# A change to a kernel

A Trainium2 kernel in Tile. Each change is traced through the code before it is run; then its result is given, and at the end why.

## The inputs

From the reference program:

~~~python
D_MODEL = 1024
BATCH = 1
SEQ = 512
DEPTH = 1
CTX_LEN = 256
GRID_W = 64
D_CONV = D_MODEL
CONV_WIDTH = 3
GLA_HEADS = 4
GLA_DK = D_MODEL // (2 * GLA_HEADS)
GLA_DV = D_MODEL // GLA_HEADS
GLA_RANK = 16
GLA_TAU = 16.0
GLA_CHUNK = 64
QK_DIM = GLA_HEADS * GLA_DK
V_DIM = GLA_HEADS * GLA_DV
D_FF = 4 * D_MODEL
N_MOD = 6
RMS_EPS = 1e-6
IN_SPLITS = (D_CONV, D_CONV, D_CONV, QK_DIM, QK_DIM, V_DIM, V_DIM, GLA_RANK, GLA_RANK, D_MODEL, D_MODEL)
N_IN = sum(IN_SPLITS)
kernel_name = "hybrid_shortconv_gla_prefix_dit_block"
_drawn_inputs = setup_inputs
def setup_inputs(seed: int = 0) -> dict:
    key = jax.random.key(seed)
    ks = jax.random.split(key, 24)
    nrm = jax.random.normal
    f32 = jnp.float32
    d = D_MODEL
    return {
        "x": nrm(ks[0], (BATCH, SEQ, d), f32),
        "c": nrm(ks[1], (BATCH, d), f32),
        "ctx": nrm(ks[2], (BATCH, CTX_LEN, d), f32),
        "c_ctx": nrm(ks[3], (d,), f32),
        "w_ada": nrm(ks[4], (DEPTH, d, N_MOD * d), f32) * (0.5 * d ** -0.5),
        "b_ada": nrm(ks[5], (DEPTH, N_MOD * d), f32) * 0.01,
        "g_norm1": 1.0 + 0.01 * nrm(ks[6], (DEPTH, d), f32),
        "w_in": nrm(ks[7], (DEPTH, d, N_IN), f32) * d ** -0.5,
        "b_in": nrm(ks[8], (DEPTH, N_IN), f32) * 0.01,
        "conv_w": nrm(ks[9], (DEPTH, CONV_WIDTH, D_CONV), f32) * CONV_WIDTH ** -0.5,
        "w_conv_out": nrm(ks[10], (DEPTH, D_CONV, d), f32) * D_CONV ** -0.5,
        "w_a2_f": nrm(ks[11], (DEPTH, GLA_RANK, QK_DIM), f32) * GLA_RANK ** -0.5,
        "b_a_f": 1.0 + 0.1 * nrm(ks[12], (DEPTH, QK_DIM), f32),
        "w_a2_b": nrm(ks[13], (DEPTH, GLA_RANK, QK_DIM), f32) * GLA_RANK ** -0.5,
        "b_a_b": 1.0 + 0.1 * nrm(ks[14], (DEPTH, QK_DIM), f32),
        "g_gla_norm": 1.0 + 0.01 * nrm(ks[15], (DEPTH, V_DIM), f32),
        "w_gla_out": nrm(ks[16], (DEPTH, V_DIM, d), f32) * V_DIM ** -0.5,
        "w_o": nrm(ks[17], (DEPTH, d, d), f32) * d ** -0.5,
        "g_norm2": 1.0 + 0.01 * nrm(ks[18], (DEPTH, d), f32),
        "w_up": nrm(ks[19], (DEPTH, d, D_FF), f32) * d ** -0.5,
        "w_down": nrm(ks[20], (DEPTH, D_FF, d), f32) * D_FF ** -0.5,
        "g_final": 1.0 + 0.01 * nrm(ks[21], (d,), f32),
    }
def setup_inputs(seed=0):
    import zlib
    import numpy as np
    out = dict(_drawn_inputs(seed))
    spreads = {}
    factors = {'ctx': 17.419,
     'c_ctx': 25.816,
     'b_ada': 3.232,
     'g_norm1': 21.391,
     'b_in': 23.159,
     'w_a2_f': 5.052,
     'b_a_f': 200.0,
     'w_a2_b': 3.294,
     'b_a_b': 179.631,
     'g_gla_norm': 200.0,
     'g_norm2': 200.0,
     'g_final': 158.323}
    for name, (base, spread) in spreads.items():
        noise = np.random.default_rng([zlib.crc32(name.encode()), seed]).standard_normal(out[name].shape)
        drawn = base * np.exp(spread * noise) if base else spread * noise
        out[name] = __import__('jax').numpy.asarray(drawn.astype(out[name].dtype))
    for name, factor in factors.items():
        out[name] = (out[name] * factor).astype(out[name].dtype)
    return out
~~~

## The kernel

This version passes the check below. Parts that the changes do not touch are left out, as marked.

~~~python
from contextlib import ExitStack
import concourse.bass as bass
import concourse.tile as tile
from concourse import mybir
from concourse._compat import with_exitstack
from concourse.masks import make_identity
F32 = mybir.dt.float32
F32R = mybir.dt.float32r
BF16 = mybir.dt.bfloat16
I32 = mybir.dt.int32
AF = mybir.ActivationFunctionType
ALU = mybir.AluOpType
P = 128
HP = P // 2
D = 1024
SEQ = 512
CTX = 256
KT = D // P
MT = SEQ // P
MC = CTX // P
HEADS = 4
DK = 128
DV = 256
RANK = 16
TAU = 16.0
EPS = 1e-6
GRID_W = 64
D_FF = 4 * D
NFF = D_FF // P
LEVELS = 7
C_XA, C_B, C_C, C_Q, C_K, C_V, C_R = 0, 1024, 2048, 3072, 3584, 4096, 5120
C_LRF, C_LRB, C_GA, C_GB = 6144, 6160, 6176, 7200
NRAW = 4
NW = 5
NBLK = 37
NKEEP = 16
MODS_FROM = 44
PAD = 24
LAST_SUMS = 42
EARLY = (0, 16, 1, 17)
PAIRS = [(f, f + NFF // 2) for f in range(NFF // 2) if f not in EARLY]
TABLES = "natural_log_exp_and_others"
@with_exitstack
def hybrid_block_kernel(
    es: ExitStack,
    tc: tile.TileContext,
    x, c, ctx, c_ctx, w_ada, b_ada, g_norm1, w_in, b_in, conv_w, w_conv_out,
    w_a2_f, b_a_f, w_a2_b, b_a_b, g_gla_norm, w_gla_out, w_o, g_norm2,
    w_up, w_down, g_final, out,
):
    nc = tc.nc
    x, ctx, w_ada, w_in = x[0], ctx[0], w_ada[0], w_in[0]
    conv_w, w_conv_out, w_gla_out, w_o = conv_w[0], w_conv_out[0], w_gla_out[0], w_o[0]
    w_up, w_down, b_in, b_ada, out = w_up[0], w_down[0], b_in[0], b_ada[0], out[0]
    const = es.enter_context(tc.tile_pool(name="const", bufs=1))
    sp = es.enter_context(tc.tile_pool(name="sp", bufs=4))
    wp = es.enter_context(tc.tile_pool(name="wp", bufs=NW))
    kp = es.enter_context(tc.tile_pool(name="kp", bufs=NKEEP))
    pp = es.enter_context(tc.tile_pool(name="pp", bufs=8, space=bass.MemoryType.PSUM))
    dp = es.enter_context(tc.tile_pool(name="dp", bufs=1, space=bass.MemoryType.DRAM))
    bp = tc.alloc_tile_pool(name="bp", bufs=NBLK)
    class Engine:
        ordered = False
        def __init__(self, engine):
            self.engine = engine
        def __getattr__(self, name):
            op = getattr(self.engine, name)
            def traced(*args, **kwargs):
                ins = op(*args, **kwargs)
                if Engine.ordered:
                    tc.keep_in_program_order(ins)
                return ins
            return traced
    act, dve, pe = Engine(nc.scalar), Engine(nc.vector), Engine(nc.tensor)
    def blk(name, dt=F32):
        return bp.tile([P, 512], dt, tag="blk", name=name)
    def kblk(name, dt=F32):
        return kp.tile([P, 512], dt, tag="kb", name=name)
    def big(name):
        t = [kp.tile([P, 4, 512], F32R, tag="big", name=f"{name}_{i}", bufs=4) for i in range(2)]
        return t, [t[k // 4][:, k % 4, :] for k in range(KT)]
    def psum(name):
        return pp.tile([P, 512], F32, tag="ps", name=name)
    def raw_tile(name):
        return wp.tile([P, 1024], F32, tag="raw", name=name, bufs=NRAW)
    def pinned(ins):
        tc.keep_in_program_order(ins)
    def split(src, hi, lo, keep=False):
        for ins in (act.copy(out=hi, in_=src),
                    dve.tensor_tensor(out=lo, in0=src, in1=hi.bitcast(F32), op=ALU.subtract)):
            if keep:
                pinned(ins)
    def parts_of(name, src):
        got = blk(name + "h", F32R), blk(name + "l", F32R)
        split(src, *got)
        return got
    latest = [None]
    def weights(name, src):
        raw = raw_tile("r_" + name)
        a, b = src.shape[1], src.shape[2]
        nc.sync.dma_start(out=raw.rearrange("p (a b) -> p a b", a=a), in_=src)
        hi = wp.tile([P, 1024], F32R, tag="hi", name="h_" + name)
        lo = wp.tile([P, 1024], F32R, tag="lo", name="l_" + name)
        split(raw, hi, lo, name == "up")
        latest[0] = lo
        return hi.rearrange("p (a b) -> p a b", a=a), lo.rearrange("p (a b) -> p a b", a=a)
    def mm3(ps, lh, ll, rh, rl, start, stop, late=False, more=False):
        pe.matmul(ps, lh, rh, start=start, stop=False, skip_group_check=more)
        for l, r in ((ll, rh), (lh, rl)) if late else ((lh, rl), (ll, rh)):
            pe.matmul(ps, l, r, start=False, stop=stop and r is (rl if late else rh), skip_group_check=more)
    def cols(w, c0, n=P):
        return w[:, c0:c0 + n].rearrange("(k p) c -> p k c", p=P)
    def rows(w, k0, c0):
        return w[k0 * P:(k0 + 2) * P, c0:c0 + 512].rearrange("(k p) c -> p k c", p=P)
    def rstd(name, ss, n):
        w = ss.shape[1]
        v = sp.tile([P, w], F32, tag="rs_v", name="v_" + name)
        y = sp.tile([P, w], F32, tag="rs_y", name="y_" + name)
        t = sp.tile([P, w], F32, tag="rs_t", name="t_" + name)
        dve.tensor_scalar(out=v, in0=ss, scalar1=1.0 / n, scalar2=EPS, op0=ALU.mult, op1=ALU.add)
        act.activation(out=t, in_=v, func=AF.Ln)
        act.activation(out=y, in_=t, func=AF.Exp, scale=-0.5)
        dve.tensor_tensor(out=t, in0=v, in1=y, op=ALU.mult)
        dve.tensor_tensor(out=t, in0=t, in1=y, op=ALU.mult)
        dve.tensor_scalar(out=t, in0=t, scalar1=-0.5, scalar2=1.5, op0=ALU.mult, op1=ALU.add)
        dve.tensor_tensor(out=y, in0=y, in1=t, op=ALU.mult)
        return y
    def rstd_col(name, first, last, n):
        b, v, y, t = (sp.tile([P, 1], F32, tag="rc_" + i, name=f"{i}_{name}") for i in "bvyt")
        dve.tensor_scalar(out=b, in0=first, scalar1=1.0 / n, scalar2=EPS, op0=ALU.mult, op1=ALU.add)
        act.activation(out=t, in_=last, func=AF.Ln, scale=1.0 / n, bias=b)
        act.activation(out=y, in_=t, func=AF.Exp, scale=-0.5)
        dve.scalar_tensor_tensor(out=v, in0=last, scalar=1.0 / n, in1=b, op0=ALU.mult, op1=ALU.add)
        dve.scalar_tensor_tensor(out=t, in0=y, scalar=y, in1=v, op0=ALU.mult, op1=ALU.mult)
        dve.tensor_scalar(out=t, in0=t, scalar1=-0.5, scalar2=1.5, op0=ALU.mult, op1=ALU.add)
        return y, t
    def vec(eng, dst, r0, src):
        n = src.shape[0] // P
        pinned(eng.dma_start(out=dst[r0:r0 + n, :], in_=src.rearrange("(r q) -> r q", q=P)))
    vec_a = blk("vec_a")[0:88, 0:P]
    vec_b = blk("vec_b")[0:97, 0:P]
    vec(nc.sync, vec_a, 0, c[0])
    vec(nc.sync, vec_a, 8, c_ctx)
    def ada_raw(k, q):
        if k % 2:
            raw = wp.tile([P, 1024], F32, tag=("hi", "lo")[q], name=f"wa_{k}_{q}")
        else:
            raw = raw_tile(f"wa_{k}_{q}")
        for g in range(2):
            c0 = g * D + k * P
            pinned(nc.sync.dma_start(out=raw.rearrange("p (k g m) -> p k g m", k=KT // 2, g=2)[:, :, g, :],
                                     in_=w_ada[q * 512:(q + 1) * 512, c0:c0 + P].rearrange("(k p) c -> p k c", p=P)))
        return raw
    x_tok = []
    for m in range(MT):
        t = (kblk(f"x_{m}_0"), kblk(f"x_{m}_1"))
        for hf in range(2):
            pinned((nc.sync, nc.scalar)[hf].dma_start(out=t[hf], in_=x[m * P:(m + 1) * P, hf * 512:(hf + 1) * 512]))
        x_tok.append(t)
    pinned(nc.scalar.preload_act_table_set("silu_and_others"))
    wa_first = [ada_raw(0, q) for q in range(2)]
    lr_raw = blk("lr_raw")[:, 0:KT * 2 * RANK].rearrange("p (k c) -> p k c", k=KT)
    def key_raw(k):
        wr = blk(f"wk_{k}")
        pinned(nc.sync.dma_start(out=wr, in_=w_in[k * P:(k + 1) * P, C_K:C_K + 512]))
        return wr
    key_raws = {0: key_raw(0)}
    mod_w = {0: wa_first}
    for k in (1, 2):
        mod_w[k] = [ada_raw(k, q) for q in range(2)]
        key_raws[k] = key_raw(k)
    raw_q = raw_tile("r_q0")
    pinned(nc.sync.dma_start(out=raw_q.rearrange("p (a b) -> p a b", a=KT), in_=cols(w_in, C_Q)))
    ident = const.tile([P, P], F32, name="ident")
    make_identity(nc, ident)
    lev = blk("lev", I32)[:, 0:HP]
    par = blk("par", I32)[:, 0:HP]
    pinned(nc.gpsimd.iota(lev, pattern=[[1, HP]], base=0, channel_multiplier=0))
    pinned(nc.gpsimd.iota(par, pattern=[[0, HP]], base=0, channel_multiplier=1))
    ones = const.tile([P, P], F32, name="ones")
    nc.gpsimd.memset(ones, 1.0)
    a2 = blk("a2")
    silu_w = blk("silu_w")[:, 0:KT * 32].rearrange("p (k c) -> p k c", k=KT)
    tc.keep_in_program_order(nc.vector.memset(silu_w, 0.0))
    nc.gpsimd.memset(a2, 0.0)
    nc.gpsimd.memset(vec_b[96:97, :], 0.0)
    vec(nc.gpsimd, vec_a, 16, b_ada)
    vec(nc.gpsimd, vec_a, 64, g_norm1[0])
    vec(nc.gpsimd, vec_a, 72, g_norm2[0])
    vec(nc.gpsimd, vec_a, 80, g_gla_norm[0])
    vec(nc.gpsimd, vec_b, 0, b_in[0:C_LRF])
    vec(nc.gpsimd, vec_b, 48, b_in[C_GA:])
    nc.gpsimd.dma_start(out=vec_b[64:88, :], in_=conv_w.rearrange("t (r q) -> (t r) q", q=P))
    vec(nc.gpsimd, vec_b, 88, b_a_f[0])
    vec(nc.gpsimd, vec_b, 92, b_a_b[0])
    for s, (c0, w) in enumerate(((C_LRF, w_a2_f), (C_LRB, w_a2_b))):
        for i in range(3):
            r0 = 64 * s + 16 * i
            nc.gpsimd.dma_start(out=vec_b[96:97, r0:r0 + 16], in_=b_in[c0:c0 + RANK].unsqueeze(0))
            nc.gpsimd.dma_start(out=a2[r0:r0 + 16, :], in_=w[0])
    nc.sync.dma_start(out=lr_raw, in_=cols(w_in, C_LRF, 2 * RANK))
    col_a = const.tile([P, 88], F32, name="col_a")
    col_b = const.tile([P, 97], F32, name="col_b")
    def ca(i):
        return col_a[:, i:i + 1]
    def cb(i):
        return col_b[:, i:i + 1]
    def sum_sq(dst, src, eng):
        junk = kp.tile([P, src.shape[1]], BF16, tag="junk", name="junk", bufs=2)
        if eng is act:
            act.activation(out=junk, in_=src, func=AF.Square, accum_out=dst)
        else:
            dve.scalar_tensor_tensor(out=junk, in0=src, scalar=1.0, in1=src, op0=ALU.mult, op1=ALU.mult, accum_out=dst)
    def scaled(eng, dst, src, scale):
        if eng is act:
            return act.activation(out=dst, in_=src, func=AF.Copy, scale=scale)
        else:
            return dve.tensor_scalar(out=dst, in0=src, scalar1=scale, scalar2=None, op0=ALU.mult)
    def token_sums(toks, ss, m):
        for hf in range(2):
            sum_sq(ss[:, m, hf:hf + 1], toks[m][hf], (act, dve)[hf])
    def token_rstd(name, ss):
        tot = sp.tile([P, ss.shape[1]], F32, tag="rs_s", name="s_" + name)
        dve.tensor_tensor(out=tot, in0=ss[:, :, 0], in1=ss[:, :, 1], op=ALU.add)
        return rstd(name, tot, D)
    def normalized(toks, r, hf, c0=0, c1=512):
        for m in range(len(toks)):
            t = toks[m][hf][:, c0:c1]
            scaled((act, dve)[m % 2], t, t, r[:, m:m + 1])
    def modulated(ps, hi, lo, tmp, m, sh):
        act.activation(out=hi, in_=ps, func=AF.Identity, scale=m, bias=sh)
        act.activation(out=tmp, in_=ps, func=AF.Identity, scale=m, bias=sh)
        dve.tensor_tensor(out=lo, in0=tmp, in1=hi.bitcast(F32), op=ALU.subtract)
    def low_rank_products(ps, h, k0):
        for k in range(k0, k0 + 4):
            g = slice(32 * (k - k0), 32 * (k - k0) + 32)
            pe.matmul(ps[g], lr_raw[:, k, :], h[k], start=k0 == 0, stop=k0 > 0)
    def low_rank_parts(ps, n):
        parts = blk("lrp")[:, 0:n]
        act.copy(out=parts, in_=ps)
        return parts
    def low_rank_sum(parts, n):
        ps = psum("ps_lrs")[:, 0:n]
        pe.matmul(ps, lr_sel, parts, start=True, stop=True)
        return ps
    def constants():
        ps = psum("ps_vb")
        pe.transpose(out=ps[:, 0:97], in_=vec_b, identity=ident[:97, :97])
        dve.tensor_copy(out=col_b, in_=ps[:, 0:97])
        a2h, a2l = blk("a2h", F32R), blk("a2l")
        act.copy(out=a2h, in_=a2)
        dve.tensor_tensor(out=a2l, in0=a2, in1=a2h.bitcast(F32), op=ALU.subtract)
        dve.tensor_scalar(out=a2l, in0=a2l, scalar1=m_2, scalar2=None, op0=ALU.mult)
        dve.scalar_tensor_tensor(out=a2s, in0=a2h.bitcast(F32), scalar=m_01, in1=a2l, op0=ALU.mult, op1=ALU.add)
    masks = bp.tile([P, LEVELS - 1, HP], I32, name="masks", bufs=1)
    ident2 = bp.tile([P, HP], F32, name="ident2", bufs=1)
    ones_r = const.tile([P, P], F32R, name="ones_r")
    row_m = const.tile([P, 3], F32, name="row_m")
    m_02 = const.tile([P, 1], F32, name="m_02")
    m_01 = const.tile([P, 1], F32, name="m_01")
    m_1, m_2 = row_m[:, 1:2], row_m[:, 2:3]
    a2s = blk("a2s", F32R)
    mod = const.tile([P, KT, 2, 2], F32, name="mod")
    c_hi, c_lo, c_f32, h_f32, wk = [], [], [], [], []
    _, h_hi = big("hh")
    _, h_lo = big("hl")
    def key_weights(k):
        wr = key_raws.pop(k)
        wk.append((blk(f"wkh_{k}", F32R), blk(f"wkl_{k}", F32R)))
        split(wr, *wk[k])
    def mod_products(k, part=(0, KT), psm=None):
        psm = psm or psum("ps_mod")
        for kk in range(*part):
            g = slice(32 * (kk % 4), 32 * (kk % 4) + 32)
            w = mod_w[k][kk // 4].rearrange("p (k n) -> p k n", k=KT // 2)
            pe.matmul(psm[g, 0:256], silu_w[:, kk, :], w[:, kk % 4, :], start=kk < 4, stop=kk >= 4)
        return psm
    def mod_rows(k, psm=None):
        psm = psm or mod_products(k)
        sm = bp.tile([P, 256], F32, tag="sm", name="sm", bufs=2)
        act.copy(out=sm, in_=psm[:, 0:256])
        return sm
    def mod_cols(k, sm):
        psm = psum("ps_mc")
        for g in range(2):
            pe.matmul(psm[:, 2 * g:2 * g + 2], sm[:, g * P:(g + 1) * P], sel[:, 0:2], start=True, stop=True)
        dve.tensor_scalar(out=mod[:, k, 0, :], in0=psm[:, 0:2], scalar1=ca(16 + k), scalar2=None, op0=ALU.add)
        dve.tensor_scalar(out=mod[:, k, 1, :], in0=psm[:, 2:4], scalar1=ca(24 + k), scalar2=ca(64 + k), op0=ALU.add, op1=ALU.mult)
    def transposed(name, toks, k):
        pst = psum(name)
        for m in range(len(toks)):
            pe.transpose(out=pst[:, m * P:(m + 1) * P], in_=toks[m][k // 4][:, (k % 4) * P:(k % 4 + 1) * P], identity=ident)
        return pst
    def latent_h(k, pst=None):
        pst = pst or transposed("ps_xt", x_tok, k)
        h_f32.append(blk("h_f32"))
        modulated(pst, h_hi[k], h_lo[k], h_f32[k], mod[:, k, 1, 0:1], mod[:, k, 0, 0:1])
# ... lines 298 to 305 left out
    dve.tensor_scalar(out=ident2, in0=ident2, scalar1=2.0, scalar2=None, op0=ALU.mult)
    act.copy(out=ones_r, in_=ones)
    tmp_g = const.tile([P, 2, 4], F32, name="tmp_g")
    dve.tensor_reduce(out=tmp_g, in_=ident.rearrange("p (s g r) -> p s g r", s=2, g=4), axis=mybir.AxisListType.X, op=ALU.add)
# ... lines 310 to 312 left out
    sel = const.tile([P, 32], F32, name="sel")
    dve.tensor_reduce(out=sel, in_=ident.rearrange("p (g c) -> p c g", g=4), axis=mybir.AxisListType.X, op=ALU.add)
    lr_sel = bp.tile([P, P], F32, name="lr_sel", bufs=1)
    dve.memset(lr_sel, 0.0)
    for s in range(2):
        dve.tensor_copy(out=lr_sel[:, 64 * s:64 * s + 48].rearrange("p (i r) -> p i r", i=3),
                        in_=sel[:, 16 * s:16 * s + 16].unsqueeze(1).to_broadcast([P, 3, RANK]))
    ps = psum("ps_c")
    pe.transpose(out=ps[:, 0:16], in_=vec_a[0:16, :], identity=ident[:16, :16])
    idle = psum("ps_w")
    def warm(n):
        for _ in range(n):
            pe.matmul(idle, ones_r, ones_r.unsqueeze(1).to_broadcast([P, 4, P]), start=True, stop=True)
    warm(9)
    silu_c = const.tile([P, KT, 2], F32, name="silu_c")
    act.activation(out=silu_c, in_=ps[:, 0:16].rearrange("p (s k) -> p k s", s=2), func=AF.Silu)
    dve.tensor_copy(out=silu_w[:, :, 0:2], in_=silu_c)
    pinned(nc.scalar.preload_act_table_set(TABLES))
    ss_x = const.tile([P, MT, 2], F32, name="ss_x")
    for m in range(MT):
# ... lines 333 to 340 left out
    dve.tensor_copy(out=col_a, in_=ps[:, 0:88])
    dve.tensor_scalar(out=col_a[:, 24:24 + KT], in0=col_a[:, 24:24 + KT], scalar1=1.0, scalar2=None, op0=ALU.add)
    mod_products(0, (4, 8), psm)
    sm = mod_rows(0, psm)
    pst = transposed("ps_xt", x_tok, 0)
    mod_cols(0, sm)
    key_weights(0)
    warm(6)
    ps_k = [psum(f"ps_k{h}") for h in range(HEADS)]
    ps_lr = psum("ps_lr")
    ps_q0 = psum("ps_q0")
    latent_h(0, pst)
    normalized(x_tok, r_x, 0, P)
    key_weights(1)
    for m in range(MT):
        nc.gpsimd.tensor_scalar(out=x_tok[m][1], in0=x_tok[m][1], scalar1=r_x[:, m:m + 1], scalar2=None, op0=ALU.mult)
    c_tok = []
    for k in range(KT):
        Engine.ordered = k < 3
        if k == 3:
            constants()
        if k + 3 < KT:
            key_raws[k + 3] = key_raw(k + 3)
            mod_w[k + 3] = [ada_raw(k + 3, q) for q in range(2)]
        if k + 3 == KT:
            for m in range(MC):
                t = (blk(f"c_{m}_0"), blk(f"c_{m}_1"))
                for hf in range(2):
                    nc.sync.dma_start(out=t[hf], in_=ctx[m * P:(m + 1) * P, hf * 512:(hf + 1) * 512])
                c_tok.append(t)
        st, sp_ = k == 0, k == KT - 1
        if k % 4 == 3:
            low_rank_products(ps_lr, h_f32, k - 3)
        if k == KT - 1:
            lr_parts = low_rank_parts(ps_lr, SEQ)
        if k < 2:
            for h in range(HEADS):
                for part in wk[k]:
                    pe.matmul(ps_k[h], part[:, h * P:(h + 1) * P], h_hi[k], start=st and part is wk[k][0], stop=False)
            if k == 0:
                sm = mod_rows(1)
            for h in range(HEADS):
                if h == 2 * (1 - k):
                    mod_cols(k + 1, sm)
                    latent_h(k + 1)
                pe.matmul(ps_k[h], wk[k][0][:, h * P:(h + 1) * P], h_lo[k], start=False, stop=False)
            sm = mod_rows(k + 2)
        for h in range(HEADS if k > 1 else 0):
            if h == 0 and 2 < k < KT - 1:
                sm = mod_rows(k + 1)
            if h == 2 and k < KT - 1:
                with tc.high_priority(offset=60):
                    mod_cols(k + 1, sm)
                    latent_h(k + 1)
            mm3(ps_k[h], wk[k][0][:, h * P:(h + 1) * P], wk[k][1][:, h * P:(h + 1) * P], h_hi[k], h_lo[k], st, sp_, st)
        for kk in range(4) if k == 3 else range(k, k + (k > 3)):
            mm3(ps_q0, wq[0][:, kk, :], wq[1][:, kk, :], h_hi[kk], h_lo[kk], kk == 0, kk == KT - 1)
        if k + 2 < KT:
            key_weights(k + 2)
        if k == 2:
            wq = [wp.tile([P, 1024], F32R, tag=t, name=t + "_q0") for t in ("hi", "lo")]
            split(raw_q, *wq)
            wq = [t.rearrange("p (a b) -> p a b", a=KT) for t in wq]
    t_sum = [[dp.tile([P, 2, 512], F32, tag=f"t{i}_{p}", name=f"t{i}_{p}") for p in range(NFF // 4)] for i in range(4)]
    tick = const.tile([1, 1], F32, name="tick")
    const.tile([P, PAD], F32, name="pad")
    def quarter(j, hf, p):
        return rows(w_down, 16 * j + 2 * p, 512 * hf)
    def weight_sums():
        groups = range(NFF // 4)
        todo = [(i, p, quarter(0, i, p), False) for p in groups for i in range(2)]
        todo += [(i, p, quarter(i, 1, p), True) for p in groups for i in range(2)]
        for i, j, hf in ((2, 1, 1), (3, 1, 0)):
            todo += [(i, p, t_sum[(0, 2)[i - 2]][p], False) for p in groups]
            todo += [(i, p, quarter(j, hf, p), True) for p in groups]
        for i, p, src, add in todo:
            pinned(nc.gpsimd.tensor_copy(out=tick, in_=latest[0][0:1, 0:1].bitcast(F32)))
            pinned(nc.gpsimd.dma_start(out=t_sum[i][p], in_=src, **({"accum_op": ALU.add} if add else {})))
            yield
    def down_weights(n, p):
        if n in (2, 3, 5, 6):
            return weights("dn", t_sum[{2: 0, 3: 2, 5: 1, 6: 3}[n]][p])
        return weights("dn", quarter(*{0: (1, 0), 1: (0, 0), 4: (1, 1)}[n], p))
    up_raws = {}
    def up_raw(p):
        if p < len(PAIRS) and p not in up_raws:
            up_raws[p] = [raw_tile(f"r_up_{f}") for f in PAIRS[p]]
            for raw, f in zip(up_raws[p], PAIRS[p]):
                nc.sync.dma_start(out=raw.rearrange("p (a b) -> p a b", a=KT), in_=cols(w_up, f * P))
    def up_sum(p, i):
        if p < len(PAIRS):
            ra, rb = up_raws[p]
            (a0, a1), (b0, b1) = ((r[:, 0:512], r[:, 512:1024]) for r in (ra, rb))
            if i == 1:
                pinned(nc.gpsimd.tensor_tensor(out=b0, in0=a0, in1=b0, op=ALU.add))
            elif i == 2:
                dve.tensor_tensor(out=b1, in0=b0, in1=b1, op=ALU.add)
            elif i == 3:
                pinned(nc.gpsimd.tensor_tensor(out=a0, in0=b1, in1=a0, op=ALU.subtract))
            else:
                dve.tensor_tensor(out=a1, in0=a1, in1=b1, op=ALU.add)
    up_w = {}
    def up_weights(p, item):
        if p < len(PAIRS):
            ra, rb = up_raws[p]
            src = {"ua": ra, "ub": rb[:, 512:1024], "ut": rb, "uc": ra}[item]
            hi = wp.tile([P, 1024], F32R, tag="hi", name=f"h_{item}")[:, 0:src.shape[1]]
            lo = wp.tile([P, 1024], F32R, tag="lo", name=f"l_{item}")[:, 0:src.shape[1]]
            split(src, hi, lo, p < 1)
            latest[0] = lo
            up_w[p, item] = tuple(t.rearrange("p (a b) -> p a b", b=P) for t in (hi, lo))
    class Stream:
        def __init__(self, plan, ahead, hold):
            self.plan, self.ahead, self.hold = plan, ahead, hold
            self.done, self.used, self.live, self.ready = 0, 0, 0, {}
        def pump(self):
            while self.done < self.hold and self.live < NW and self.done < self.used + self.ahead:
                name, src = self.plan[self.done]
                self.ready[self.done] = (name, src() if callable(src) else weights(name, src))
                self.done += 1
                self.live += 1
        def take(self, name):
            self.used += 1
            self.pump()
            got, w = self.ready.pop(self.used - 1)
            assert got == name, (got, name)
            return w
        def free(self):
            self.live -= 1
            self.pump()
    plan = [("v", rows(w_in, 2 * g, C_V + 512 * hf)) for hf in range(2) for g in range(KT // 2)]
    plan.append(("q", cols(w_in, C_Q + DK)))
    for j in range(KT):
        plan += [("xa", cols(w_in, C_XA + j * P)), ("c", cols(w_in, C_C + j * P)), ("b", cols(w_in, C_B + j * P))]
        if j in (1, 4):
            plan.append(("q", cols(w_in, C_Q + (2 if j == 1 else 3) * DK)))
    for name, w, c0 in (("ga", w_in, C_GA), ("co", w_conv_out, 0), ("r", w_in, C_R), ("gb", w_in, C_GB), ("go", w_gla_out, 0)):
        plan += [(name, cols(w, c0 + j * P)) for j in range(KT)]
    plan += [("wo", rows(w_o, 2 * g, 512 * hf)) for hf in range(2) for g in range(KT // 2)]
    plan += [("up", cols(w_up, f * P)) for f in EARLY]
    hold = len(plan)
    plan += [("dn", lambda n=n, p=p: down_weights(n, p)) for n in range(7) for p in range(NFF // 4)]
    ws = Stream(plan, 3, hold)
    def low_rank(name, ps, n):
        full, hi, st = blk("lrf_" + name)[:, 0:n], blk("lrh_" + name, F32R)[:, 0:n], blk("lrs_" + name, F32R)[:, 0:n]
        act.activation(out=hi, in_=ps, func=AF.Identity, bias=cb(96))
        dve.tensor_scalar(out=full, in0=ps, scalar1=cb(96), scalar2=None, op0=ALU.add)
        dve.tensor_tensor(out=full, in0=full, in1=hi.bitcast(F32), op=ALU.subtract)
        dve.tensor_scalar(out=full, in0=full, scalar1=m_1, scalar2=None, op0=ALU.mult)
        dve.scalar_tensor_tensor(out=st, in0=hi.bitcast(F32), scalar=m_02, in1=full, op0=ALU.mult, op1=ALU.add)
        return st
    def log_decay(name, st, h, s, dst):
        n = dst.shape[1]
        ps = psum("ps_g" + name)[:, 0:n]
        bias = cb(88 + 4 * s + h)
        pe.matmul(ps, a2s[64 * s:64 * s + 64, h * DK:(h + 1) * DK], st[64 * s:64 * s + 64, :], start=True, stop=True)
        t = blk("ld_" + name)[:, 0:n]
        act.activation(out=t, in_=ps, func=AF.Abs, bias=bias)
        act.activation(out=t, in_=t, func=AF.Exp, scale=-1.0)
        act.activation(out=t, in_=t, func=AF.Ln, bias=1.0)
        dve.tensor_scalar(out=dst, in0=ps, scalar1=bias, scalar2=0.0, op0=ALU.add, op1=ALU.min)
        dve.tensor_tensor(out=dst, in0=dst, in1=t, op=ALU.subtract)
    q_t, k_lat, k_ctx = [None] * HEADS, [], []
    v_lat = [[None, None] for _ in range(MT)]
    v_ctx = [[None, None] for _ in range(MC)]
    lr_lat = low_rank("l", low_rank_sum(lr_parts, SEQ), SEQ)
    q_t[0] = blk("q_0")
    dve.tensor_scalar(out=q_t[0], in0=ps_q0, scalar1=cb(24), scalar2=float(DK) ** -0.5, op0=ALU.add, op1=ALU.mult)
    for h in range(HEADS):
        k_lat.append(blk(f"k_{h}"))
        act.activation(out=k_lat[h], in_=ps_k[h], func=AF.Identity, bias=cb(28 + h))
    ss_c = const.tile([P, MC, 2], F32, name="ss_c")
# ... lines 513 to 515 left out
    for hf in range(2):
        normalized(c_tok, r_c, hf)
    lr_ctx = []
    def v_of(vt, cc, h):
        return vt[cc][h // 2][:, (h % 2) * DV:(h % 2 + 1) * DV]
    o_tok = [[kblk(f"o_{m}_{hf}") for hf in range(2)] for m in range(MT)]
    zero = bp.tile([P, CTX], F32, name="zero", bufs=1)
    nc.gpsimd.memset(zero, 0.0)
    s0 = [None] * HEADS
    def ctx_state(h):
        s0[h] = blk(f"s0_{h}")
# ... lines 527 to 537 left out
        for s in range(2):
            act.activation(out=w[s], in_=w[s], func=AF.Exp, scale=1.0 / TAU)
            dve.tensor_tensor(out=w[s], in0=w[s], in1=k_ctx[h], op=ALU.mult)
        yield
# ... lines 542 to 550 left out
        for s in range(2):
            for m in range(MC):
                ks = slice((2 * s + m) * P, (2 * s + m + 1) * P)
                mm3(ps[:, s * DV:(s + 1) * DV], kw[0][:, ks], kw[1][:, ks], *vc[m], m == 0, m == MC - 1)
        act.copy(out=s0[h], in_=ps)
    def scores(bank, k, q, off):
        ps = bank.rearrange("p (c t) -> p c t", c=MT)
        for m in range(MT):
            for g in range(2):
                s0, t0 = m * P + g * HP, m * P + (g ^ off) * HP
                pe.matmul(ps[g * HP:(g + 1) * HP, m, :], k[:, s0:s0 + HP], q[:, t0:t0 + HP], start=True, stop=True)
        return ps
    def values_of(name, vt, h):
        got = []
        for m in range(len(vt)):
            if m % 2 == 0:
                hi, lo = blk(name + "h", F32R), blk(name + "l", F32R)
            ms = slice((m % 2) * DV, (m % 2 + 1) * DV)
            got.append((hi[:, ms], lo[:, ms]))
            split(v_of(vt, m, h), *got[m])
        return got
    def pairs(t, hb):
        return t.rearrange("p (n two h) -> p n two h", two=2, h=hb)
    def attention(h):
        kk = k_lat[h]
        cst = ctx_state(h)
        def ctx_step():
            if lr_ctx and v_ctx[MC - 1][h // 2] is not None:
                next(cst, None)
        while q_t[h] is None:
# ... lines 581 to 584 left out
        log_decay("b", lr_lat, h, 1, lrb)
        nc.gpsimd.memset(lrf, 0.0)
        nc.gpsimd.memset(lpb, 0.0)
        sc = blk("sc").rearrange("p (c t) -> p c t", c=MT)
        scd = blk("scd")[:, 0:MT * HP].rearrange("p (c t) -> p c t", c=MT)
# ... lines 590 to 592 left out
        waiting = []
        def level_scores():
# ... lines 595 to 598 left out
            for l, ps in got:
                if l < LEVELS - 1:
                    dve.copy_predicated(scd, masks[:, l, :].unsqueeze(1).to_broadcast([P, MT, HP]), ps)
                else:
                    for g in range(2):
                        gs, t0 = slice(g * HP, (g + 1) * HP), (1 - g) * HP
                        act.copy(out=sc[gs, :, t0:t0 + HP], in_=ps[gs])
                        dve.tensor_copy(out=sc[gs, :, g * HP:(g + 1) * HP], in_=scd[gs])
        for l in range(LEVELS + 1):
# ... lines 608 to 627 left out
            else:
                for t in (lrf, lpb, lpf, lrb):
                    act.activation(out=t, in_=t, func=AF.Exp, scale=1.0 / TAU)
                edge = sp.tile([P, 2, MT], F32, tag="edge", name="edge")
# ... lines 632 to 655 left out
        for _ in cst:
# ... lines 657 to 660 left out
        def state_parts(i, sb):
            p2 = parts_of("st", sb)
            for s in range(2):
                st_p[s][orders[s][i]] = [t[:, s * DV:(s + 1) * DV] for t in p2]
# ... lines 665 to 680 left out
        ss = sp.tile([P, MT], F32, tag="rs_s", name="ss_o")
# ... lines 682 to 701 left out
        for hf in range(2):
# ... lines 703 to 717 left out
        for hf in range(2):
            split(acc[hf], *parts[hf])
        yield
        for hf in range(2):
# ... lines 722 to 726 left out
    def all_attention():
        for h in range(HEADS):
            yield from attention(h)
    sh2 = const.tile([P, KT], F32, name="sh2")
# ... lines 731 to 738 left out
        for hf in range(2):
# ... lines 740 to 743 left out
    def tiles(name, act, wt):
        ps = psum("ps_" + name)
        for k in range(KT):
            mm3(ps, wt[0][:, k, :], wt[1][:, k, :], act[k][0], act[k][1], k == 0, k == KT - 1)
        return ps
    h_lat = list(zip(h_hi, h_lo))
    def project(name, act=None):
        wt = ws.take(name)
        ps = tiles(name, act or h_lat, wt)
        ws.free()
        return ps
    def context_h():
        for k in range(KT):
            pst = transposed("ps_ct", c_tok, k)
            if k % 2 == 0:
                bh, bl, bf = kblk(f"ch_{k}", F32R), kblk(f"cl_{k}", F32R), blk("c_f32")
            o = CTX * (k % 2)
            c_hi.append(bh[:, o:o + CTX])
            c_lo.append(bl[:, o:o + CTX])
            c_f32.append(bf[:, o:o + CTX])
            modulated(pst[:, 0:CTX], c_hi[k], c_lo[k], c_f32[k], mod[:, k, 1, 1:2], mod[:, k, 0, 1:2])
    ya, gate, gb, og = [], [], [], []
    def projections():
        for hf in range(2):
# ... lines 768 to 801 left out
        def query(h):
            ps = project("q")
            q_t[h] = blk(f"q_{h}")
            dve.tensor_scalar(out=q_t[h], in0=ps, scalar1=cb(24 + h), scalar2=float(DK) ** -0.5, op0=ALU.add, op1=ALU.mult)
# ... lines 806 to 842 left out
    def gates():
        rgs = []
        for j in range(KT):
            ps = project("r")
            rg = blk("rg")
            pinned(act.activation(out=rg, in_=ps, func=AF.Silu, bias=cb(40 + j)))
            rgs.append(rg)
            if j % 2:
# ... lines 851 to 856 left out
        for j in range(KT):
            ps = project("gb")
            gb.append(kblk("gb"))
            pinned(act.activation(out=gb[j], in_=ps, func=AF.Sigmoid, bias=cb(56 + j)))
            yield
        pinned(nc.scalar.preload_act_table_set(TABLES))
    att, mods, sums = all_attention(), second_mods(), weight_sums()
    for i, _ in enumerate(projections()):
        next(att, None)
        for _ in range(min(i, 1) + (i % 5 == 4)):
# ... lines 867 to 870 left out
    for _ in att:
        next(mods, None)
    for _ in gates():
        next(mods, None)
    for _ in mods:
# ... lines 876 to 878 left out
    for j in range(KT):
# ... lines 880 to 884 left out
        split(gb[j], *y[j])
    x1 = [[None, None] for _ in range(MT)]
    xr = [[None, None] for _ in range(MT)]
    ss2 = const.tile([P, MT, 2], F32, name="ss2")
    for hf in range(2):
        for m in range(MT):
            xr[m][hf] = blk("xr")
            nc.sync.dma_start(out=xr[m][hf], in_=x[m * P:(m + 1) * P, hf * 512:(hf + 1) * 512])
    def residual1(m, hf, ps):
        t = kblk(f"x1_{m}_{hf}")
        dve.tensor_tensor(out=t, in0=ps, in1=ada[2][hf], op=ALU.mult)
        dve.tensor_tensor(out=t, in0=t, in1=xr[m][hf], op=ALU.add)
        sum_sq(ss2[:, m, hf:hf + 1], t, act)
        x1[m][hf] = t
    ps_y = [psum("ps_y") for _ in range(MT)]
    for g in range(KT // 2):
# ... lines 901 to 907 left out
    for _ in last_mod:
# ... lines 909 to 912 left out
    def second_half(m):
        ms = slice(m * P, (m + 1) * P)
        ps = psum("ps_y")
        for k in range(KT):
            mm3(ps, y[k][0][:, ms], y[k][1][:, ms], wo1[k // 2][0][:, k % 2, :], wo1[k // 2][1][:, k % 2, :], k == 0, k == KT - 1)
            if m == MT - 1 and k in (1, 3):
                ws.free()
        with tc.high_priority(offset=150):
# ... lines 921 to 924 left out
            for hf in range(2):
                xn.append(blk("xn"))
                dve.scalar_tensor_tensor(out=xn[hf], in0=x1[m][hf], scalar=y_, in1=ada[4][hf], op0=ALU.mult, op1=ALU.mult)
        for hf in range(2):
            nc.gpsimd.dma_start(out=x1_d[m][:, hf, :], in_=x1[m][hf])
        return xn
    def second_h(m, xn):
        ms = slice(m * P, (m + 1) * P)
        for hf in range(2):
# ... lines 934 to 944 left out
    x1_d = [dp.tile([P, 2, 512], F32, tag=f"x1_{m}", name=f"x1_{m}") for m in range(MT)]
    def up_half(ps, wt, n0):
        for k in range(KT):
            mm3(ps[:, n0:n0 + 256], wt[0][:, k, :], wt[1][:, k, :], h2_hi[k][:, n0:n0 + 256], h2_lo[k][:, n0:n0 + 256], k == 0, k == KT - 1)
    KH = KT // 2
    h2_f = [[] for _ in range(MT)]
    def left_sums(m):
        (a11, a12), (a21, a22) = h2_f[m], h2_f[m + 2]
        s1, s2, s3, s4 = (kblk(f"s{i}").rearrange("p (k c) -> p k c", k=KH) for i in range(4))
        for out, a, b, op in ((s1, a21, a22, ALU.subtract), (s2, s1, a11, ALU.subtract),
                              (s4, s2, a12, ALU.add), (s3, a11, a21, ALU.subtract)):
            dve.tensor_tensor(out=out, in0=a, in1=b, op=op)
        return s1, s2, s3, s4
# ... lines 958 to 976 left out
    mp = es.enter_context(tc.tile_pool(name="mp", bufs=1, reuse_waits="tile"))
    ug = [None] * (NFF // 4)
    def u_of(f):
        g = f // 4
        if ug[g] is None:
            ug[g] = mp.tile([P, 2, 4, 256], F32, tag="ug", name=f"ug_{g}", bufs=NFF // 4)
        return ug[g][:, :, f % 4, :]
    def relu_sq(f, ps):
        t = kblk("relu")
        act.activation(out=t, in_=ps, func=AF.Relu)
        act.activation(out=u_of(f), in_=t.rearrange("p (n c) -> p n c", n=2), func=AF.Square)
    def relu_sq_half(f, n, t, src):
        act.activation(out=t, in_=src, func=AF.Relu)
        act.activation(out=u_of(f)[:, n, :], in_=t, func=AF.Square)
    TA, TB = slice(0, 256), slice(256, 512)
# ... lines 992 to 994 left out
    s_t = [[[mp.tile([P, 4, 256], F32R, tag="sp", name=f"s{i}{c}", bufs=4)] for c in "hl"] for i in (1, 2)]
    s_t += [[[kblk(f"s{i}{c}_{j}", F32R).rearrange("p (a c) -> p a c", a=2) for j in range(2)] for c in "hl"] for i in (3, 4)]
    l_s = [[tuple(t[k * len(t) // KH][:, k % (KH // len(t)), :] for t in i) for k in range(KH)] for i in s_t]
    def keep(i, m, f):
        for j, (hi, lo) in enumerate(zip(*s_t[i])):
            n = hi.shape[1]
            split(f[:, j * n:(j + 1) * n, :], *(t[:, :, m * P:(m + 1) * P] for t in (hi, lo)))
# ... lines 1002 to 1016 left out
    NG = NFF // 8
# ... lines 1018 to 1021 left out
    LEFT = (a_2, a_1, s_1, s_1, a_2, s_1, a_22)
    def left_step(n, g):
        if n == 2:
            dve.tensor_tensor(out=s_1[g](), in0=s_1[g](), in1=a_22[g](), op=ALU.subtract)
        elif n == 3:
            dve.tensor_tensor(out=s_1[g](), in0=s_1[g](), in1=a_1[g](), op=ALU.subtract)
        elif n == 4:
            dve.tensor_tensor(out=a_2[g](), in0=a_2[g](), in1=s_1[g](), op=ALU.add)
        elif n == 5:
            dve.scalar_tensor_tensor(out=s_1[g](), in0=s_1[g](), scalar=-1.0, in1=a_22[g](), op0=ALU.mult, op1=ALU.subtract)
    pair_of = [None]
    def left_parts(n, b):
        src = LEFT[n][b // 2]()[:, 2 * (b % 2):2 * (b % 2) + 2].rearrange("p a b -> p (a b)")
        if n == 0 and b < 4:
            t = mp.tile([P, 2, 512], F32R, tag="sp", name=f"ap_{n}_{b}", bufs=4)
            got = [t[:, i, :] for i in range(2)]
        else:
            if b % 2 == 0:
                pair_of[0] = kp.tile([P, 4, 512], F32R, tag="big", name=f"ap_{n}_{b}", bufs=4)
            got = [pair_of[0][:, 2 * (b % 2) + i, :] for i in range(2)]
        split(src, *got)
        return [t.rearrange("p (a m c) -> p a m c", a=2, m=2) for t in got]
    class Pair:
        def __init__(self, p):
            self.p, self.f = p, PAIRS[p]
            self.pa, self.pb, self.pc = (psum(n)[:, 0:256] for n in ("ps_ua", "ps_ub", "ps_uc"))
            self.q, self.t = ([t[:, TA], t[:, TB]] for t in (kblk("uq"), kblk("ut")))
        def product(self, ps, item, k0, left, first=True):
            w = up_w[self.p, item]
            for k in range(KH):
                mm3(ps, w[0][:, k0 + k, :], w[1][:, k0 + k, :], *left[k], first and k == 0, k == KH - 1, more=not first)
    def first_products(n):
        n.product(n.pa, "ua", 0, l_11)
    def first_c11(n):
        n.product(n.pb, "ua", KH, l_12)
        dve.tensor_tensor(out=n.q[0], in0=n.q[0], in1=n.pb, op=ALU.add)
    def last_c21(n):
        relu_sq_half(n.f[0], 1, n.t[1], n.pa)
        if n.f[0] % 4 == 3:
            left_step(2, n.f[0] // 4)
    now, before = Pair(0), None
    first_products(now)
    act.copy(out=now.q[0], in_=now.pa)
    first_c11(now)
    for p in range(len(PAIRS)):
        nxt = Pair(p + 1) if p + 1 < len(PAIRS) else None
        Engine.ordered = nxt is not None
        up_sum(p + 1, 1)
        up_weights(p + 1, "ua")
        now.product(now.pc, "ut", 0, l_s[0])
        relu_sq_half(now.f[0], 0, now.q[0], now.q[0])
        act.copy(out=now.q[1], in_=now.pc)
        now.product(now.pa, "ut", KH, l_s[1], False)
        if before:
            last_c21(before)
        act.copy(out=now.t[0], in_=now.pa)
        up_weights(p + 1, "ub")
        now.product(now.pc, "ub", 0, l_s[3], False)
        dve.tensor_tensor(out=now.t[0], in0=now.pc, in1=now.t[0], op=ALU.subtract)
        relu_sq_half(now.f[1], 0, now.t[0], now.t[0])
        up_sum(p + 1, 2)
        up_sum(p + 1, 4)
        up_sum(p + 1, 3)
        if nxt:
            first_products(nxt)
        else:
            ws.hold, ws.live = len(plan), 2
            ws.pump()
        now.product(now.pa, "uc", 0, l_s[2], False)
        dve.tensor_tensor(out=now.q[1], in0=now.q[1], in1=now.pa, op=ALU.subtract)
        up_weights(p + 1, "ut")
        if nxt:
            act.copy(out=nxt.q[0], in_=nxt.pa)
        relu_sq_half(now.f[1], 1, now.q[1], now.q[1])
        if nxt:
            first_c11(nxt)
        up_weights(p + 1, "uc")
        now.product(now.pa, "uc", KH, l_22, False)
        up_raw(p + 3)
        now, before = nxt, now
        for _ in range(1 + p % 2):
            next(sums, None)
# ... lines 1104 to 1107 left out
    for hf in range(2):
        gf.append(kblk(f"gf_{hf}"))
        nc.gpsimd.dma_start(out=gf[hf], in_=g_final[hf * 512:(hf + 1) * 512].partition_broadcast(P))
    ss3 = const.tile([P, MT, 3], F32, name="ss3")
    for m in range(MT):
        x1[m] = [kblk(f"x1b_{m}_{hf}") for hf in range(2)]
        for hf in range(2):
            nc.sync.dma_start(out=x1[m][hf], in_=x1_d[m][:, hf, :])
    def block(ps, m, lp, wt, i, cs, start, stop, more=False):
        mm3(ps, lp[0][:, i, m, :], lp[1][:, i, m, :], wt[0][:, i, cs], wt[1][:, i, cs], start, stop, more=more)
    NB, AHEAD = 2 * NG, 4
    ALL = slice(0, 512)
    def product(n, ps, first, parts, upto=NB):
        for b in range(upto):
            if b % 2 == 0 and 2 <= n < 5:
                left_step(n + 1, b // 2)
            lp = parts.pop(0)
            nxt = (n, b + AHEAD) if b + AHEAD < NB else (n + 1, b + AHEAD - NB)
            wt = ws.take("dn")
            for i in range(2):
                for m in range(2):
                    block(ps[m], m, lp, wt, i, ALL, first and b + i == 0, b == NB - 1 and i == 1, not first)
            ws.free()
            if nxt[0] < 7:
                parts.append(left_parts(*nxt))
    def pair(name):
        return [psum(name) for _ in range(2)]
    def add_to(m, hf, src):
        t = kblk("x2_tmp")
        dve.tensor_tensor(out=t, in0=src, in1=ada[5][hf], op=ALU.mult)
        dve.tensor_tensor(out=x1[m][hf], in0=x1[m][hf], in1=t, op=ALU.add)
    def finished(m):
        for hf in range(2):
            sum_sq(ss3[:, m, hf:hf + 1], x1[m][hf], act)
        y3, t3 = rstd_col("n3", ss3[:, m, 0:1], ss3[:, m, 1:2], D)
        dve.tensor_tensor(out=y3, in0=y3, in1=t3, op=ALU.mult)
        for hf in range(2):
            dve.scalar_tensor_tensor(out=x1[m][hf], in0=x1[m][hf], scalar=y3, in1=gf[hf], op0=ALU.mult, op1=ALU.mult)
            (nc.sync, act)[hf].dma_start(out=out[m * P:(m + 1) * P, hf * 512:(hf + 1) * 512], in_=x1[m][hf])
    parts = [left_parts(0, b) for b in range(AHEAD)]
    ps_b = pair("ps_db")
    product(0, ps_b, True, parts)
    q = []
    for m in range(2):
        q.append(kblk("q"))
        act.copy(out=q[m], in_=ps_b[m])
    ps_a = pair("ps_da")
    product(1, ps_a, True, parts)
# ... lines 1156 to 1161 left out
    for m in range(2):
        q.append(kblk("q"))
        act.copy(out=q[m], in_=ps_c[m])
    product(3, ps_a, False, parts)
    w = mp.tile([P, 2, 512], F32, tag="sp", name="w", bufs=4)
# ... lines 1167 to 1180 left out
    for m in range(2, 4):
        sum_sq(ss3[:, m, 0:1], x1[m][1], act)
        dve.tensor_tensor(out=x1[m][1], in0=x1[m][1], in1=gf[1], op=ALU.mult)
    ps_d = pair("ps_dd")
    LAST = 4
    product(6, ps_d, True, parts, NB - LAST)
    wd = [ws.take("dn") for _ in range(LAST)]
    for mi in range(2):
        m, last = 2 + mi, mi == 1
        pieces = [(0, 256), (256, 512)] if last else [(0, 512)]
        tmp = mp.tile([P, 2, 512], F32, tag="sp", name="tail", bufs=4)[:, 0, :] if last else kblk("tail")
        for i, (c0, c1) in enumerate(pieces):
            cs = slice(c0, c1)
            ps, x2, tt = ps_d[mi][:, cs], x1[m][0][:, cs], tmp[:, cs]
            if i == 1:
                dve.tensor_tensor(out=tt, in0=ps, in1=ada[5][0][:, cs], op=ALU.mult)
                dve.tensor_tensor(out=x2, in0=x2, in1=tt, op=ALU.add)
                ps = psum("ps_e")[:, cs]
            for b in range(LAST):
                for j in range(2):
                    block(ps, mi, parts[b], wd[b], j, cs, i == 1 and b + j == 0, b == LAST - 1 and j == 1)
            with tc.high_priority(offset=100):
                dve.tensor_tensor(out=tt, in0=ps, in1=ada[5][0][:, cs], op=ALU.mult)
                dve.tensor_tensor(out=x2, in0=x2, in1=tt, op=ALU.add)
                sum_sq(ss3[:, m, i + 1:i + 2], x2, act)
                if i == 1:
                    dve.tensor_tensor(out=ss3[:, m, 0:1], in0=ss3[:, m, 0:1], in1=ss3[:, m, 1:2], op=ALU.add)
                dve.tensor_tensor(out=x2, in0=x2, in1=gf[0][:, cs], op=ALU.mult)
        with tc.high_priority(offset=100):
            y3, t3 = rstd_col("n3", ss3[:, m, 0:1], ss3[:, m, i + 1:i + 2], D)
        for hf in range(2):
            dve.tensor_scalar(out=x1[m][hf], in0=x1[m][hf], scalar1=y3, scalar2=t3, op0=ALU.mult, op1=ALU.mult)
            (nc.sync, act)[hf].dma_start(out=out[m * P:(m + 1) * P, hf * 512:(hf + 1) * 512], in_=x1[m][hf])
_INS = ['x', 'c', 'ctx', 'c_ctx', 'w_ada', 'b_ada', 'g_norm1', 'w_in', 'b_in', 'conv_w', 'w_conv_out',
        'w_a2_f', 'b_a_f', 'w_a2_b', 'b_a_b', 'g_gla_norm', 'w_gla_out', 'w_o', 'g_norm2', 'w_up', 'w_down', 'g_final']
_OUTS = [((1, 512, 1024), 'float32')]
def kernel(**inputs):
    import numpy as _np
    import concourse.bacc as _bacc
    import concourse.tile as _tile
    from concourse import mybir as _mybir
    from concourse.bass_utils import run_bass_kernel_spmd as _run
    nc = _bacc.Bacc("TRN2", target_bir_lowering=False, num_devices=1)
    arrays, args = {}, []
    for name in _INS:
        a = _np.ascontiguousarray(inputs[name])
        arrays[f"in_{name}_dram"] = a
        args.append(nc.dram_tensor(f"in_{name}_dram", a.shape, _mybir.dt.from_np(a.dtype), kind="ExternalInput").ap())
    for i, (shape, dtype) in enumerate(_OUTS):
        dt = _mybir.dt.from_np(_np.dtype(dtype))
        args.append(nc.dram_tensor(f"out_{i}_dram", shape, dt, kind="ExternalOutput").ap())
    with _tile.TileContext(nc) as tc:
        hybrid_block_kernel(tc, *args)
    r = _run(nc, [arrays], core_ids=[0])
    got = tuple(r.results[0][f"out_{i}_dram"] for i in range(len(_OUTS)))
    return got[0]
~~~

## The check

Each version is built for the chip and then run in the instruction-level simulator with its race detector on. The run must end, and the outputs must be finite and agree with the reference within bounds. A version can fail by a data race, a semaphore race, a deadlock, NaN or inf, wrong values, a read of memory that it has not written, or a refusal by the build. The simulator fills memory that was never written with NaN and refuses most reads of bytes that still belong to an earlier tile. Tile gives a tile its slot at its first write; tiles of one tag take their slots in the order in which the code first writes them, while other ready work may be reordered; a deadlock over slots is found when the kernel is built. The race detector takes semaphore waits and drains, with what follows from them, as order. Queue order serves between TensorE's matmuls and transposes, except in the row-tile case below; on another engine it does not order a compute instruction's write after an earlier compute instruction's read, whatever the distance. It also counts as data races, when nothing orders them, two engines on one PSUM bank and 32-partition quadrant, reads included; two matmuls from different row tiles of one tiling mode into one bank and quadrant; and two Pool instructions in which different Q7 cores both read or both write the same 16 partitions, the cores being counted from each operand's start partition. A wait on an engine's compute instruction covers its earlier compute instructions. Most reads of SBUF or PSUM bytes last written under another tensor's name are refused, padding included.

## Change 1, to the kernel above

~~~diff
--- before.py
+++ after.py
@@ -141,15 +141,15 @@
     vec_b = blk("vec_b")[0:97, 0:P]
     vec(nc.sync, vec_a, 0, c[0])
     vec(nc.sync, vec_a, 8, c_ctx)
-    def ada_raw(k, q):
+    def ada_raw(k, q, queue=nc.sync, raw=None):
         if k % 2:
             raw = wp.tile([P, 1024], F32, tag=("hi", "lo")[q], name=f"wa_{k}_{q}")
         else:
-            raw = raw_tile(f"wa_{k}_{q}")
+            raw = raw or raw_tile(f"wa_{k}_{q}")
         for g in range(2):
             c0 = g * D + k * P
-            pinned(nc.sync.dma_start(out=raw.rearrange("p (k g m) -> p k g m", k=KT // 2, g=2)[:, :, g, :],
-                                     in_=w_ada[q * 512:(q + 1) * 512, c0:c0 + P].rearrange("(k p) c -> p k c", p=P)))
+            pinned(queue.dma_start(out=raw.rearrange("p (k g m) -> p k g m", k=KT // 2, g=2)[:, :, g, :],
+                                   in_=w_ada[q * 512:(q + 1) * 512, c0:c0 + P].rearrange("(k p) c -> p k c", p=P)))
         return raw
     x_tok = []
     for m in range(MT):
@@ -158,14 +158,15 @@
             pinned((nc.sync, nc.scalar)[hf].dma_start(out=t[hf], in_=x[m * P:(m + 1) * P, hf * 512:(hf + 1) * 512]))
         x_tok.append(t)
     pinned(nc.scalar.preload_act_table_set("silu_and_others"))
-    wa_first = [ada_raw(0, q) for q in range(2)]
+    wa_early = raw_tile("wa_0_0")
+    wa_late = ada_raw(0, 1)
     lr_raw = blk("lr_raw")[:, 0:KT * 2 * RANK].rearrange("p (k c) -> p k c", k=KT)
     def key_raw(k):
         wr = blk(f"wk_{k}")
         pinned(nc.sync.dma_start(out=wr, in_=w_in[k * P:(k + 1) * P, C_K:C_K + 512]))
         return wr
     key_raws = {0: key_raw(0)}
-    mod_w = {0: wa_first}
+    mod_w = {}
     for k in (1, 2):
         mod_w[k] = [ada_raw(k, q) for q in range(2)]
         key_raws[k] = key_raw(k)
@@ -188,6 +189,7 @@
     vec(nc.gpsimd, vec_a, 64, g_norm1[0])
     vec(nc.gpsimd, vec_a, 72, g_norm2[0])
     vec(nc.gpsimd, vec_a, 80, g_gla_norm[0])
+    mod_w[0] = [ada_raw(0, 0, nc.gpsimd, wa_early), wa_late]
     vec(nc.gpsimd, vec_b, 0, b_in[0:C_LRF])
     vec(nc.gpsimd, vec_b, 48, b_in[C_GA:])
     nc.gpsimd.dma_start(out=vec_b[64:88, :], in_=conv_w.rearrange("t (r q) -> (t r) q", q=P))
~~~

### Trace

1. Hunks in order.
 - Hunk 1 (`ada_raw`): adds `queue=nc.sync` and `raw=None`. For even `k` the tile may be handed in, and both DMAs of a tile go to `queue`. Tags touched: "raw" for even `k`, "hi"/"lo" for odd `k`.
 - Hunk 2: `wa_first` is split into `wa_early = raw_tile("wa_0_0")`, which is only a tile() call, and `wa_late = ada_raw(0, 1)`, which is written at once on sync. `mod_w` starts empty.
 - Hunk 3: `mod_w[0] = [ada_raw(0, 0, nc.gpsimd, wa_early), wa_late]`, placed after four `vec_a` loads on the gpsimd queue. Tile wa_0_0 is first written here.

2. Hunk 1, defaults. Calls without new arguments, such as `ada_raw(k, q)` for k = 1..7, get `queue=nc.sync`, `raw=None`, so `raw or raw_tile(...)` makes a fresh tile. Odd `k` overwrites `raw` as before. The form `raw or ...` on a tile matches `psm = psm or mod_products(k)`, which runs with a real tile in `mod_rows(0, psm)`. The default arguments are behaviour-preserving.

3. Is the gpsimd DMA legal? Source and destination are both F32, so there is no cast; the destination is SBUF [128, 4, 128] through `[:, :, g, :]`, with partitions in dim 0. The Trainium skill's DMA page lets the Pool queue issue plain copies through software descriptor generation. The operand is fine. For g = 0 and 1 the two DMAs fill complementary columns of the 1024-wide row, so every byte read by `mod_products` is written under the name wa_0_0.

4. Is `mod_w[0]` bound before use? Hunk 3 lies before `col_a`, before the `mod_products` definition and before the call `mod_products(0, (4, 8), psm)`. `mod_w[1]` and `mod_w[2]` are assigned independently. There is no key error in Python.

5. Space: no tile is added and no size changes. The "raw" tag still has `bufs=NRAW`, 4 slots of 4096 bytes per partition.

6. Slots of tag "raw", before the change. First writes in code order: wa_0_0, wa_0_1, wa_2_0, wa_2_1, then r_q0. That is five tiles on four slots. r_q0 takes the slot of wa_0_0 once the matmuls reading wa_0_0 are done; those matmuls read `silu_w` and wa_0_0 and wait for no later tile of the tag, so the wait is met.

7. Slots after the change. A slot is given at first write, so `wa_early = raw_tile("wa_0_0")` reserves nothing. First writes in code order are now:
 - wa_0_1, from `wa_late = ada_raw(0, 1)`;
 - wa_2_0 and wa_2_1, from the loop `for k in (1, 2)` (k = 1 uses hi/lo);
 - r_q0, from `raw_q = raw_tile("r_q0")` and its pinned sync DMA;
 - wa_0_0, from hunk 3.
 The first four fill all four slots. wa_0_0 is fifth and must wait until one of the four is released. Which of them can be released without wa_0_0?

8. wa_0_1. Its readers are `mod_products(0, (4, 8), psm)`, with `kk` = 4..7 and `w = mod_w[0][1]`. These have `start=kk < 4` false, so they accumulate into `psm[g, 0:256]`, and `psm` is passed in, having been started earlier. The start matmuls are those with `kk` = 0..3, which read `mod_w[0][0]`, that is wa_0_0. Their call falls in left-out lines 333 to 340, but the printed continuation has no other starter for these columns of `psm`. The kk = 4..7 matmuls follow the kk = 0..3 ones by the write-after-write dependency on the same PSUM tile. So the release of wa_0_1 needs wa_0_0 loaded. This candidate is circular.

9. wa_2_0 and wa_2_1. Their only reader is `mod_products(2)`, from `sm = mod_rows(k + 2)` at k = 0. Their data operands are `silu_w` and the wa_2 tiles, so could these run ahead? Their output is a new `psum("ps_mod")` of tag "ps". Tiles of one tag are first written in code order, and `psm` for k = 0 is an earlier tile of the same tag whose first write is the matmul reading wa_0_0. `ps_k[0..3]` of the same tag also precede it: their first write, at k = 0, reads `h_hi[0]`, which needs `mod[:, 0]` through `latent_h(0, pst)`, and so `mod_cols(0, sm)` and `psm`. This path is circular too.

10. r_q0. Its reader is `split(raw_q, *wq)` at `k == 2`. The hi tag before it holds wa_1_0, wa_3_0 and wa_5_0, and with `bufs=NW` = 5 a slot would exist, so a lack of slots in the hi tag does not block it. However `Engine.ordered = k < 3` is true at k = 2, so `act.copy(out=hi, in_=src)` and the dve subtract are kept in program order behind the ordered act and dve work of k = 0 and 1. That work includes `modulated(...)` in `latent_h(k + 1)` and the `act.copy(out=sm, ...)` of `mod_rows(1)`, whose psum tile comes after `psm` in tag order. All of it waits for wa_0_0. The split cannot run early, so r_q0 is not released.

11. Could wa_0_0's DMA be written before r_q0 by reordering? Same-tag first writes keep code order in any case: `raw_q`'s DMA line precedes hunk 3. The order of step 7 stands.

12. Could an extra raw tile release a slot? The later raw tiles, wa_4 and wa_6, are requested inside the k loop after wa_0_0, and no raw tile precedes wa_0_1. None helps.

13. Remaining place: the Pool queue. `vec(nc.gpsimd, vec_b, ...)` and the a2 loads come behind the blocked wa_0_0 DMA in code order. The first two `vec_b` loads are pinned behind it and add further stuck work, but are not needed for the cycle.

14. Weighing: wa_0_0's first write waits for a slot held by wa_0_1, wa_2_0, wa_2_1 or r_q0, and every one is read only after matmuls that read wa_0_0. The cycle does not depend on timing. Nothing reaches wrong values or a race, since a deadlock over slots is found when the kernel is built. The forecast is a deadlock; the residual doubt lies only in the left-out lines that start `psm`.

Verdict before the run: it deadlocks (chance of passing: 4 in 100).

### Result

The version deadlocked.

~~~text
DeadlockException: Deadlock detected!
Tile wa_0_0_96 (needed by I-141, InstDMACopy from kernel.py::151) is waiting for a slot of tag 'raw' of pool 'wp' (bufs=4); all of that tag's slots are held by r_q0_119, wa_0_1_97, wa_2_0_111, wa_2_1_114.
If the tiles on a line above must be live at the same time, raise bufs= for their tag or give some of them another tag.
  line 1234, in kernel: with _tile.TileContext(nc) as tc:
~~~

## Trying a fix

Steps 7 to 10 found it: wa_0_0_96 lacks a slot while r_q0_119, wa_0_1_97, wa_2_0_111 and wa_2_1_114 fill bufs=4. The repair must first write wa_0_0 before r_q0. Moving r_q0's load keeps wa_0_0 on gpsimd after the vec_a loads.

~~~diff
--- before.py
+++ after.py
@@ -171,6 +171,4 @@
         mod_w[k] = [ada_raw(k, q) for q in range(2)]
         key_raws[k] = key_raw(k)
-    raw_q = raw_tile("r_q0")
-    pinned(nc.sync.dma_start(out=raw_q.rearrange("p (a b) -> p a b", a=KT), in_=cols(w_in, C_Q)))
     ident = const.tile([P, P], F32, name="ident")
     make_identity(nc, ident)
@@ -191,4 +189,6 @@
     vec(nc.gpsimd, vec_a, 80, g_gla_norm[0])
     mod_w[0] = [ada_raw(0, 0, nc.gpsimd, wa_early), wa_late]
+    raw_q = raw_tile("r_q0")
+    pinned(nc.sync.dma_start(out=raw_q.rearrange("p (a b) -> p a b", a=KT), in_=cols(w_in, C_Q)))
     vec(nc.gpsimd, vec_b, 0, b_in[0:C_LRF])
     vec(nc.gpsimd, vec_b, 48, b_in[C_GA:])
~~~

First writes become wa_0_1, wa_2_0, wa_2_1, wa_0_0, r_q0. The first four fit NRAW = 4, and r_q0 waits for the k = 0 matmuls, which need no later sync load. Tile count and space stay the same, and `raw_q` is still bound before its split at k == 2. The remaining risk is a second slot wait in other tags caused by the changed schedule, or one resting on the left-out lines; it looks small. Chance of passing: 91 in 100.

The patched version passed the check.

The run confirms that with `raw_q`'s load placed after wa_0_0's, the check finds no fault; it was not run on a chip. The patch cures the fault, adds no wait beyond r_q0's wait for a slot, as before the change, and gives up no part of the change. Binding `mod_w[0]` just above `raw_q` is another place; it would put wa_0_0's DMAs ahead of the iotas and `vec_a` loads on gpsimd, and was not tested. The try's "must" is too strong: one more slot for tag "raw", as the message suggests, would also give wa_0_0 a place without a new order, if the space allows it; that was not tested either.

## Why change 1 failed

The rule is Tile's: a tile gets its slot at its first write, and tiles of one tag are first written in code order, so a tile() call placed early reserves nothing. Before the change, wa_0_0 was written first and its slot was freed by its own products, which wait for no later tile of the tag. The fifth tile, r_q0, could therefore wait safely.

On a chip. The build stops while the instructions are being ordered, so no program exists and nothing reaches a chip.

The trace in hindsight. The forecast of a deadlock was right. Step 7 decided it, by listing the first writes of tag "raw" in code order; steps 8 to 10 argued that no holder can be released.

Step 8 rested on left-out lines for the call that starts `psm`. The message settles the holders and the waiting tile, not each release path. The patched version changes only the place of r_q0's load and passes, which bears out the order as the fault.

To carry over. When a load is moved later while its tile() call stays in place, list the tag's first writes in their new order against `bufs`. Where the moved tile comes after the slots are full, check that some earlier holder can be released without it.
